# Adaptive-norm block with dilated attention, gated convolution and convolutional gated FFN

A Trainium2 kernel in Tile, and a series of changes to it. Each change is traced through the code, then its result is given.

The kernel keeps 544 tokens as two halves of 272 columns and forms the fp32 products of its large projections from three fp32r matmuls on high and low parts made by `split` on the scalar and vector engines. Weights stream through rotating buffers such as `raw_w`, `whi` and `ghi`, sums build up in PSUM, and attention, convolution and modulation work is interleaved by generators. For the last two tiles of the output projection, the `keep` blocks serve both halves, and the `first` blocks then take over their `ghi` and `glo` slots. Meanwhile `prepare` works through the `prep` queue: `normalized`, `shifted` and `blocks` turn chunks of `x2` into `bhi` and `blo`, the operands of the first FFN products. The framework generates semaphores and slot waits from recorded tile accesses, and `pin` and `issue_after` constrain the issue order.

## The inputs

The reference program's inputs, by name, type and shape:

~~~text
x_prompt: float32 [1, 512, 2048]
x_sample: float32 [8, 4, 2048]
cache_win_k: float32 [1, 8, 2048, 16, 64]
cache_win_v: float32 [1, 8, 2048, 16, 64]
state_conv_a: float32 [1, 8, 30, 1024]
state_ffn_conv: float32 [1, 8, 2, 11264]
c_prompt: float32 [1, 2048]
c_sample: float32 [8, 2048]
norm_mix_g: float32 [1, 2048]
norm_ffn_g: float32 [1, 2048]
w_ada: float32 [1, 2048, 12288]
b_ada: float32 [1, 12288]
w_in: float32 [1, 2048, 5120]
conv_a_w: float32 [1, 31, 1024]
conv_a_b: float32 [1, 1024]
ln_a_g: float32 [1, 1024]
ln_a_b: float32 [1, 1024]
q_norm_g: float32 [1, 64]
k_norm_g: float32 [1, 64]
w_out: float32 [1, 2048, 2048]
w_up: float32 [1, 2048, 11264]
ffn_conv_w: float32 [1, 3, 11264]
ffn_conv_b: float32 [1, 11264]
w_down: float32 [1, 5632, 2048]
~~~

## The kernel

This version passes the check below. Parts that the changes do not touch are left out, as marked.

~~~python
from collections import deque
from contextlib import ExitStack
from functools import partial
from itertools import chain
import numpy as np
import concourse.bass as bass
import concourse.tile as tile
from concourse import mybir
F32 = mybir.dt.float32
F32R = mybir.dt.float32r
AF = mybir.ActivationFunctionType
ALU = mybir.AluOpType
AX = mybir.AxisListType
PSUM = bass.MemoryType.PSUM
P = 128
D = 2048
KT = D // P
SEQ = 512
DB = 8
DT = 4
HALF = 272
HP = 256
HS = 16
N_HEADS = 16
HD = 64
NP = N_HEADS // 2
DC = 1024
CT = DC // P
W_CONV = 31
D_FF = 5632
FT = D_FF // P
UT = 2 * FT
PAST = 2048
EPS = 1e-6
NEG = -1e30
PATTERNS = ((128, 1), (512, 4), (2048, 16))
NOLD = 896
NKEY = NOLD + DB * DT
USEG = 2 + SEQ
UW = USEG + DB * (2 + DT)
UN = UW - 2
CHUNK = 4
NCHUNK = FT // CHUNK
RAW_W = 3
RAW_S = 4
W_BUFS = 5
T_BUFS = 4
QKR = 4
XB = 1
RATE = 2.4
FRATE = 4
TAPS = 3
SIDE2 = 4
PLAN = "h1 a2 h2 a3 h3 a4 h4 a5 h5 a6 a7 h6 m s q7 n v7"
RAW_G = 4
Q = 8
YM = 3
PLAIN = 3
NFIRST = 8
FIRST = ((0, 1), (1, 1), (2, 2), (4, 2), (6, 2), (8, 2), (10, 2), (12, 2), (14, 2))
ADA_STAGES = ([(k, 16 + k, n) for k, n in FIRST] + [(32, 36, 4), (40, 44, 4)] +
              [(48 + k, 64 + k, 4) for k in (0, 4, 8, 12)] + [(80, 84, 4), (88, 92, 4)])
VISITS = ([(f % CHUNK, f + 1 - min(f + 1, CHUNK), min(f + 1, CHUNK), 0 if f == CHUNK else None)
# ... lines 64 to 67 left out
OFF_IDENT, OFF_ONES, OFF_BLK = 0, 128, 256
OFF_HMASK = 384
C_SMALL = 392
C_ROPE = 2 * 2 * HALF
C_PM = 4 * P
C_SM = NKEY
def sample_positions():
    pos = np.arange(PAST)
    keep = (pos >= PAST - 512) | (pos % 16 < DT)
    return pos[keep]
def log_mult(delta):
    m = np.zeros(delta.shape, np.int64)
    for window, dil in PATTERNS:
        m += (delta >= 0) & (delta <= window) & (delta % dil == 0)
    return np.where(m > 0, 8.0 * np.log(np.maximum(m, 1)), NEG).astype(np.float32)
def token_positions():
    s = np.tile(PAST + np.arange(DT), DB // 2)
    return np.concatenate([np.arange(256), s, np.arange(256, 512), s])
def constants():
# ... lines 87 to 96 left out
    rope = np.concatenate([np.tile(cos, (4, 1)), np.tile(np.concatenate([-sin, sin]), (2, 1))], axis=1)
# ... lines 98 to 106 left out
def build(ctx, tc, A):
    nc = tc.nc
    def pool(name, bufs=1, space=None, side=None, to=ctx):
        kw = {"name": name, "bufs": bufs}
        if space is not None:
            kw["space"] = space
        if side is not None:
            kw["side"] = side
        return to.enter_context(tc.tile_pool(**kw))
# ... lines 116 to 123 left out
    def f32(p, shape, name, **kw):
        return p.tile(shape, F32, name=name, **kw)
    def main_ps():
        return ps_main.tile([P, 2, 512], F32, name="acc")
    def halves(t):
        return t[:, :, 0:HALF]
    def pv(t):
        return t[:, :, 0:HP]
    def sv(t):
        return t[:, :, HP:HALF]
    def sv4(t):
        return t[:, :, HP:HALF].rearrange("p c (b t) -> p c b t", t=DT)
    def strided(view, dims):
        return bass.AP(view.tensor, view.offset, [list(view.ap[0])] + dims)
    def per_batch(ap):
        return ap.rearrange("p (c b o) -> p c b o", c=2, o=1).broadcast_to([P, 2, DB // 2, DT])
# ... lines 140 to 162 left out
    def raw_tile():
        return rs.tile([P, 1024], F32, name="raw_s", bufs=RAW_S)
    def load_w(src):
        raw = wp.tile([P, 1024], F32, name="raw_w", bufs=RAW_W)
        ins = nc.sync.dma_start(raw, src).ins
        return raw.rearrange("p (u a m) -> p u a m", u=2, m=P), ins
    def split_w(r3):
        hi = wp.tile([P, 4, P], F32R, name="whi", bufs=3)
        lo = wp.tile([P, 4, P], F32R, name="wlo", bufs=3)
        pace[0] = split(hi, lo, r3)
        return hi, lo
    def at(x, k):
        return [t[:, k] for t in x]
    def mm3(out, whi, wlo, xhi, xlo, start, stop):
        prods = ((whi, xhi), (whi, xlo), (wlo, xhi))
        for i, (w, x) in enumerate(prods):
            for c in range(2):
                nc.tensor.matmul(out[:, c, 0:HALF], lhsT=w, rhs=x[c],
                                 start=start and i == 0, stop=stop and i == 2)
    def mm_unit(out, src, xhi, xlo, k0, start, stop):
        raw, ins = load_w(src)
        for u in range(2):
# ... lines 185 to 190 left out
        return ins
    def mm_pair_unit(outs, src, xhi, xlo, k0, start, stop):
        raw, _ = load_w(src)
        for u in range(2):
            hi, lo = split_w(raw[:, u])
            for a in range(4):
                k = 2 * u + a // 2
                mm3(outs[a % 2], hi[:, a, :], lo[:, a, :], at(xhi, k0 + k), at(xlo, k0 + k),
                    start and k == 0, stop and k == 3)
    def run(*gens):
        for g in gens:
            for _ in g:
                pass
# ... lines 204 to 208 left out
    def tick(n):
        credit[0] = min(credit[0] + n, len(background))
        while credit[0] >= 1:
            credit[0] -= 1
            with tc.issue_after(pace[0]):
                background.popleft()()
    def interleave(main, side, rate):
        due = 0.0
        for n, _ in enumerate(main):
            if n % 2:
                next(pend[0], None)
            due += rate
            while due >= 1.0:
                due -= 1.0
                next(side, None)
    def ada_loads(s, get):
        n = ADA_STAGES[s][2]
        for i in range(KT * n // 4):
            t = get()
            nc.sync.dma_start(t, A[f"w_ada{s}"][i])
            yield t
    def behind(ins, rest):
        with tc.issue_after(ins):
            rest()
    def ada_stage(psp, tmp, s, loaded=None, banks=None):
# ... lines 234 to 236 left out
        ps = banks[0] if banks is not None else psp.tile([P, 512], F32, name="x", bufs=XB)
        loaded = loaded or ada_loads(s, raw_tile)
        def unit(i, t, first, last):
            for k in range(per):
                kt = per * i + k
                for j in range(groups):
                    c = w * (groups * k + j)
                    ins = nc.tensor.matmul(ps[32 * j:32 * j + 9, 0:w], lhsT=silc[:, kt, :], rhs=t[:, c:c + w],
                                           start=first and k == 0, stop=last and k == per - 1).ins
            return ins
# ... lines 247 to 257 left out
        st = tmp.tile([P, 256], F32, name="ast", bufs=1)
# ... lines 259 to 262 left out
        pt = banks[1] if banks is not None else psp.tile([P, 512], F32, name="m")
# ... lines 264 to 267 left out
        for u, t0 in enumerate((t_a, t_b)):
            nc.vector.tensor_tensor(
# ... lines 270 to 272 left out
                op=ALU.add)
    def scale_fold(base, gains, k0, n):
        m = modT[:, base + k0:base + k0 + n, :]
        nc.vector.scalar_tensor_tensor(
            m, m, 1.0, gains[:, k0:k0 + n].rearrange("p (k o) -> p k o", o=1).broadcast_to([P, n, 9]),
            op0=ALU.add, op1=ALU.mult)
    def wtile(tmp):
        return tmp.tile([P, 2, HALF], F32, name="w", bufs=W_BUFS)
    def newton(dst, r, v, tmp, add, mul):
        a = wtile(tmp)
        nc.vector.scalar_tensor_tensor(a, v, add, r, op0=ALU.add, op1=ALU.mult)
        nc.vector.scalar_tensor_tensor(a, a, mul, r, op0=ALU.mult, op1=ALU.mult)
        nc.vector.scalar_tensor_tensor(dst, a, 1.5, r, op0=ALU.add, op1=ALU.mult)
    def rstd_from(ps, n, tmp, dst):
        r = wtile(tmp)
        nc.scalar.activation(r, halves(ps), AF.Ln, bias=eps_t[:, 0:1], scale=1.0 / n)
        nc.scalar.activation(r, r, AF.Exp, scale=-0.5)
        newton(dst, r, halves(ps), tmp, n * EPS, -0.5 / n)
    def sumsq(acc, src, tmp, first):
        if first:
            nc.scalar.activation(acc, src, AF.Square)
        else:
            sq = wtile(tmp)
            nc.scalar.activation(sq, src, AF.Square)
            nc.vector.tensor_tensor(acc, acc, sq, op=ALU.add)
    def ones_sum(ps, w, src, start=True, stop=True):
        for c in range(2):
            nc.tensor.matmul(ps[:, c, 0:HALF], lhsT=w, rhs=src[:, c, :], start=start, stop=stop)
    def modulated(xk, rstd, sc, sh, hi, lo, xn):
        nc.vector.tensor_tensor(xn, xk, rstd, op=ALU.mult)
        nc.scalar.activation(pv(xn), pv(xn), AF.Identity, bias=modT[:, sh, 0:1], scale=modT[:, sc, 0:1])
        nc.vector.tensor_tensor(sv4(xn), sv4(xn), per_batch(modT[:, sc, 1:9]), op=ALU.mult)
        nc.vector.tensor_tensor(sv4(xn), sv4(xn), per_batch(modT[:, sh, 1:9]), op=ALU.add)
        if hi is None:
            return
        for c in range(2):
            split(hi[c], lo[c], xn[:, c])
    def gated_add(dst, ps, gate, tmp):
        nc.vector.scalar_tensor_tensor(pv(dst), pv(ps), modT[:, gate, 0:1], pv(dst),
                                       op0=ALU.mult, op1=ALU.add)
        t = tmp.tile([P, 2, HS], F32, name="tg", bufs=2)
        nc.vector.tensor_tensor(t.rearrange("p c (b t) -> p c b t", t=DT), sv4(ps),
                                per_batch(modT[:, gate, 1:9]), op=ALU.mult)
        nc.vector.tensor_tensor(sv(dst), sv(dst), t, op=ALU.add)
    pinned = [False]
    def pin(ins):
        return tc.keep_in_program_order(ins) if pinned[0] else ins
    def split(hi, lo, src):
        pin(nc.scalar.copy(hi, src))
        return pin(nc.vector.tensor_tensor(lo, src, hi.bitcast(F32), op=ALU.subtract)).ins
    def hl_tiles():
        return tuple(zip(*(hl_half(c) for c in range(2))))
    def hl_half(c):
        return [hlp.tile([P, KT, HALF], F32R, name=f"h{n}{c}") for n in ("hi", "lo")]
    def half_tile():
        return halfp.tile([P, 8, 2, HALF], F32, name="half")
# ... lines 329 to 344 left out
    def qkr_tile():
        return wk.tile([P, 2, HALF], F32, name="qkr", bufs=QKR)
# ... lines 347 to 362 left out
    with tc.issue_after(ins):
        nc.scalar.dma_start(rope, A["c_rope"])
        nc.scalar.dma_start(pm, A["c_pm"])
    def first_tile(t, blocks, k0, n):
        ps = main_ps()
        for a, (hi, lo) in enumerate(blocks):
            mm3(ps, hi, lo, xhi_k(k0 + a), xlo_k(k0 + a), a == 0, a == n - 1)
        if k0 == 0:
            nc.scalar.copy(part[:, t], halves(ps))
        else:
            nc.vector.tensor_tensor(part[:, t], halves(ps), part[:, t], op=ALU.add)
    def xhi_k(k):
        return at(hhi, k)
    def xlo_k(k):
        return at(hlo, k)
    def first_tiles(s, k0, n):
        for g in range(n):
            raw, _ = load_w(A[f"w_in0_{s}"][g])
            for u in range(2):
                hi, lo = split_w(raw[:, u])
                for j in range(4 // n):
                    first_tile((8 // n) * g + (4 // n) * u + j,
                               [(hi[:, n * j + a, :], lo[:, n * j + a, :]) for a in range(n)], k0, n)
                yield
# ... lines 387 to 397 left out
    def qk_tile(src, n, dst_new, hp):
# ... lines 399 to 406 left out
        for c in range(2):
            s_ps = psm.tile([P, 512], F32, name="m")
# ... lines 409 to 423 left out
    def attn_prompt(hp, qr, kr, vt):
        rows = [slice(HD * par, HD * par + HD) for par in range(2)]
        for qi in range(4):
            n = P * (qi + 1)
            shared = qi < 2
            def m_tile():
                return psm.tile([P, 512], F32, name="m")
            def t_tile():
                return wk.tile([P, 512], F32, name="t2k", bufs=T_BUFS)
# ... lines 433 to 444 left out
            for par, s_ps in enumerate(sps):
                p = both[:, 256 * par:256 * par + 256] if shared else t_tile()
                st = wk.tile([P, 3], F32, name="st", bufs=8)
# ... lines 448 to 491 left out
    def q_part(hp):
        src = yield from project(3 * hp)
        early[hp] = qk_tile(src, 0, qs, hp)
    def qk_pair(hp):
        if hp not in early:
            yield from q_part(hp)
        qr = early.pop(hp)
        src = yield from project(3 * hp + 1)
        kr = qk_tile(src, 1, kn, hp)
        nc.scalar.dma_start(A["o_k_p"][hp], pv(kr))
        early[hp] = qr, kr
        heads_qk.add(hp)
    def v_part(hp):
# ... lines 505 to 508 left out
        vt = wk.tile([P, 4, P], F32, name="vt", bufs=1)
        t_ps = psm.tile([P, 512], F32, name="m")
# ... lines 511 to 517 left out
    def qkv(hp):
        return chain(qk_pair(hp), v_part(hp))
    def finish_attention():
        yield from pend[0]
    def ada_rest(stages, psp, tmp):
        for s in stages:
            yield from ada_stage(psp, tmp, s)
    def gate_tile(ps_g):
        sig = wtile(wk)
        sig_ins = nc.scalar.activation(sig, halves(ps_g), AF.Sigmoid).ins
        with tc.issue_after(sig_ins):
            nc.scalar.preload_act_table_set("natural_log_exp_and_others")
        return sig
    def conv_tile(i, ps_v, sig, g_p=None, g_s=None):
        if g_p is None:
            g_p = r2p.tile([P, 30 + SEQ], F32, name="g_p", bufs=2)
            g_s = r2p.tile([P, DB, 30 + DT], F32, name="g_s", bufs=2)
# ... lines 535 to 541 left out
        def win(j):
            return g_p[:, j:j + SEQ].rearrange("p (c n) -> p c n", c=2)
        def tap(j):
            nc.vector.scalar_tensor_tensor(pa, win(j), cw[:, i, j:j + 1], pa, op0=ALU.mult, op1=ALU.add)
        def sample(c):
            pr = wk.tile([P, 4, DT, W_CONV + 1], F32, name="t2k", bufs=T_BUFS)
# ... lines 548 to 572 left out
    def attn_sample(j):
        while not {2 * j, 2 * j + 1} <= heads_qk:
            yield
        qb = r2p.tile([P, DB, 2, 32], F32, name="qb")
# ... lines 577 to 584 left out
        p = r2p.tile([P, NKEY], F32, name="p")
        st = wk.tile([P, 6], F32, name="sst", bufs=2)
        for h in range(2):
            w = hk + 32 * h
            s_ps = psm.tile([P, 512], F32, name="x", bufs=XB)
            for o in range(2):
                for n in range(2):
# ... lines 592 to 596 left out
                    for g in range(4):
                        nc.tensor.matmul(s_ps[32 * g:32 * g + 32, 0:hk], lhsT=qb[:, 2 * g + o, n, :],
                                         rhs=ks[g], start=o == 0 and n == 0, stop=o == 1 and n == 1,
                                         skip_group_check=True)
                    if h:
                        for g in range(4):
                            nc.tensor.matmul(s_ps[32 * g:32 * g + 32, hk:w], lhsT=qb[:, 2 * g + o, n, :],
                                             rhs=kn[:, 2 * j + n].rearrange("p c n -> p (c n)"),
                                             start=False, stop=o == 1 and n == 1, skip_group_check=True)
                yield
            nc.vector.tensor_tensor_reduce(p[:, h * hk:h * hk + w], s_ps[:, 0:w], smk[:, h * hk:h * hk + w], scale=1.0,
# ... lines 608 to 614 left out
        o_ps = psm.tile([P, 512], F32, name="x", bufs=XB)
        for kt in range(8):
            w = P if kt < 7 else 32
            if kt == 4:
                while not {2 * j, 2 * j + 1} <= heads:
                    yield
                vnew = r2p.tile([DB * DT, 1, 256], F32, name="vnew")
                t_ps = psm.tile([P, 512], F32, name="m")
                for n in range(2):
                    nc.tensor.transpose(t_ps[0:32, P * n:P * n + P], vn[:, 2 * j + n].rearrange("p c n -> p (c n)"), ident)
                nc.scalar.copy(vnew[:, 0], t_ps[0:32, 0:256])
            if kt % 4 == 0:
                t_ps = psm.tile([P, 512], F32, name="m")
                for q in range(4):
                    wq = P if kt + q < 7 else 32
                    nc.tensor.transpose(t_ps[0:wq, P * q:P * q + P], p[:, P * (kt + q):P * (kt + q) + wq], ident)
                pT = wk.tile([P, 512], F32, name="t2k", bufs=T_BUFS)
                if kt == 0:
                    nc.scalar.copy(pT, t_ps)
                else:
                    nc.scalar.copy(pT[:, 0:384], t_ps[:, 0:384])
                    nc.scalar.copy(pT[0:32, 384:512], t_ps[0:32, 384:512])
            rhs = []
            for u in range(2):
# ... lines 639 to 644 left out
            for g in range(4):
                c0 = P * (kt % 4) + 32 * g
                nc.tensor.matmul(o_ps[32 * g:32 * g + 32, :], lhsT=pT[0:w, c0:c0 + 32], rhs=rhs[g],
                                 start=kt == 0, stop=kt == 7)
            yield
        om = wk.tile([P, 8, HD], F32, name="t2k", bufs=T_BUFS)
        nc.vector.tensor_tensor(om, o_ps.rearrange("p (h d) -> p h d", d=HD),
                                hmask.rearrange("p (h o) -> p h o", o=1).broadcast_to([P, 8, HD]), op=ALU.mult)
        od = wk.tile([P, HD], F32, name="t2k", bufs=T_BUFS)
        nc.vector.tensor_reduce(od, om.rearrange("p h d -> p d h"), axis=AX.X, op=ALU.add)
        t_ps = psm.tile([P, 512], F32, name="m")
        nc.tensor.transpose(t_ps[0:HD, 0:P], od, ident)
        src = t_ps[0:HD, 0:P].rearrange("p (c b n r t) -> p c b n r t", c=2, n=2, r=2, t=DT)
        for n in range(2):
            for par in range(2):
                nc.scalar.copy(sv4(mixO[HD * par:HD * par + HD, 2 * j + n]), src[:, :, :, n, par, :])
        yield
    mixA = half_tile()
# ... lines 663 to 674 left out
    def stages(a, b):
        return ada_rest(range(len(FIRST) + a, len(FIRST) + b), psm, wk)
    side = chain(stages(0, 2), attn_sample(0), stages(2, 4), attn_sample(1), stages(4, 6), attn_sample(2),
                 stages(6, 7), attn_sample(3))
    ln = {}
    def ln_mean():
        tick(len(background))
        ps = main_ps()
        ones_sum(ps, ones, asum)
        ln["mean"] = wtile(wk)
        nc.scalar.activation(ln["mean"], halves(ps), AF.Copy, scale=-1.0 / DC)
        yield
# ... lines 687 to 696 left out
    def ln_apply():
        for i in range(CT):
            nc.vector.tensor_tensor(mixA[:, i], mixA[:, i], ln["rstd"], op=ALU.mult)
            ins = nc.scalar.activation(mixA[:, i], mixA[:, i], AF.Silu, bias=cw[:, i, W_CONV + 2:W_CONV + 3],
                                       scale=cw[:, i, W_CONV + 1:W_CONV + 2]).ins
        with tc.issue_after(ins):
            nc.scalar.preload_act_table_set("natural_log_exp_and_others")
        yield
    layer_norm = {"m": ln_mean, "s": ln_var, "n": ln_apply}
    steps = {"a": conv_group, "h": qkv, "q": qk_pair, "v": v_part}
    interleave(chain.from_iterable(steps[k[0]](int(k[1])) if len(k) > 1 else layer_norm[k]() for k in PLAN.split()), side, RATE)
    mhi, mlo = hl_tiles()
    def split_mixed(k0, src):
        for i in range(0, 8, 2):
            for c in range(2):
                split(mhi[c][:, k0 + i:k0 + i + 2], mlo[c][:, k0 + i:k0 + i + 2], src[:, i:i + 2, c])
    split_mixed(0, mixA)
    x2 = [half_tile()]
    nc.scalar.dma_start(x2[0], A["xT"][:, 0:8])
    def gated(m, ps, tmp):
        gated_add(x2[m // 8][:, m % 8], ps, G1 + m, tmp)
    def first_pair(h, tmp):
        pss = [main_ps(), main_ps()]
        for q in range(2):
            mm_pair_unit(pss, A["w_out0"][2 * h + q], mhi, mlo, 8 * h + 4 * q, q == 0, q == 1)
            yield
        for j in range(2):
            gated(j, pss[j], tmp)
    def conv_half():
        yield from first_pair(0, wk)
        for m in range(2, 8):
            ps = main_ps()
            mm_unit(ps, A["w_out"][m, 0], mhi, mlo, 0, True, True)
            gated(m, ps, wk)
            yield
    side = chain(finish_attention(), side)
    interleave(conv_half(), side, SIDE2)
    run(side)
    scale_fold(SC2, g_ffn, 0, KT)
    nc.scalar.dma_start(A["o_k_n"], kn)
    nc.scalar.dma_start(A["o_v_n"], vn)
# ... lines 738 to 745 left out
    psf = pool("psf", bufs=4, space=PSUM)
    x2.append(half_tile())
    nc.scalar.dma_start(x2[1], A["xT"][:, 8:16])
    ssum2 = op.tile([P, 2, HALF], F32, name="ssum", bufs=1)
    def finished(m):
        nc.scalar.dma_start(A["o_y"][m], x2[m // 8][:, m % 8])
    def rest():
        yield from first_pair(1, op)
        for m in range(2):
            finished(m)
            sumsq(ssum2, x2[0][:, m], op, m == 0)
        for m in range(2, KT - 2):
            ps = main_ps()
            for h in range(1 if m < 8 else 0, 2):
                yield mm_unit(ps, A["w_out"][m, h], mhi, mlo, 8 * h, h == 0 or m < 8, h == 1)
            gated(m, ps, op)
            finished(m)
            sumsq(ssum2, x2[m // 8][:, m % 8], op, False)
    last_ada = len(FIRST) + 7
    raw_g = deque()
    loads = ada_loads(last_ada, lambda: og.tile([P, 1024], F32, name="raw_g", bufs=RAW_G))
    def loaded():
        while True:
            yield raw_g.popleft()
    ada = ada_stage(psf, op, last_ada, loaded(), [psf.tile([P, 512], F32, name="b") for _ in range(2)])
    for i, ins in enumerate(rest()):
        if ins is not None and i >= 2:
            if i >= 5 and i % 2:
                for _ in range(2):
                    next(ada, None)
            with tc.issue_after(ins):
                t = next(loads, None)
            if t is not None:
                raw_g.append(t)
    run(ada)
    def kept(src):
        hi = og.tile([P, 4, P], F32R, name="ghi", bufs=8)
        lo = og.tile([P, 4, P], F32R, name="glo", bufs=8)
        split(hi, lo, src)
        return hi, lo
    def mm_half(out, hi, lo, xhi, xlo, c, k0, start, stop):
        for a in range(4):
            for q, (w, x) in enumerate(((hi, xhi), (hi, xlo), (lo, xhi))):
                ins = pin(nc.tensor.matmul(out[:, 0:HALF], lhsT=w[:, a], rhs=x[c][:, k0 + a],
                                           start=start and a == 0 and q == 0, stop=stop and a == 3 and q == 2,
                                           skip_group_check=True)).ins
        return ins
    def gated_half(m, c, ps):
        dst = x2[m // 8][:, m % 8, c]
        nc.vector.scalar_tensor_tensor(dst[:, 0:HP], ps[:, 0:HP], modT[:, G1 + m, 0:1], dst[:, 0:HP],
                                       op0=ALU.mult, op1=ALU.add)
        t = op.tile([P, HS], F32, name="th", bufs=2)
        gate = modT[:, G1 + m, 1 + 4 * c:5 + 4 * c].rearrange("p (b o) -> p b o", o=1).broadcast_to([P, DB // 2, DT])
        nc.vector.tensor_tensor(t.rearrange("p (b t) -> p b t", t=DT),
                                ps[:, HP:HALF].rearrange("p (b t) -> p b t", t=DT), gate, op=ALU.mult)
        nc.vector.tensor_tensor(dst[:, HP:HALF], dst[:, HP:HALF], t, op=ALU.add)
    rstd2 = op.tile([P, 2, HALF], F32, name="rstd", bufs=1)
    def squared(m, c, first):
        sq = wtile(op)[:, c]
        nc.scalar.activation(sq, x2[m // 8][:, m % 8, c], AF.Square)
        if first:
            nc.vector.tensor_tensor(ssum2[:, c], ssum2[:, c], sq, op=ALU.add)
        return sq
    def norm_half(c, sq, ins):
        ps = bank()[:, 0:HALF]
        with tc.issue_after(ins):
            nc.tensor.matmul(ps, lhsT=ones, rhs=ssum2[:, c], start=True, stop=False)
            nc.tensor.matmul(ps, lhsT=ones, rhs=sq, start=False, stop=True)
        r, a = wtile(op)[:, c], wtile(op)[:, c]
        nc.scalar.activation(r, ps, AF.Ln, bias=eps_t[:, 0:1], scale=1.0 / D)
        nc.scalar.activation(r, r, AF.Exp, scale=-0.5)
        nc.vector.scalar_tensor_tensor(a, ps, D * EPS, r, op0=ALU.add, op1=ALU.mult)
        nc.vector.scalar_tensor_tensor(a, a, -0.5 / D, r, op0=ALU.mult, op1=ALU.mult)
        nc.vector.scalar_tensor_tensor(rstd2[:, c], a, 1.5, r, op0=ALU.add, op1=ALU.mult)
    def bank():
        return psf.tile([P, 512], F32, name="b")
    def normalized(c, h, j, n):
        x = x2[h][:, j:j + n, c]
        r = rstd2[:, c].rearrange("p (o n) -> p o n", o=1).broadcast_to([P, n, HALF])
        pin(nc.vector.tensor_tensor(x, x, r, op=ALU.mult))
        k = 8 * h + j
        xs = x[:, :, HP:HALF].rearrange("p k (b t) -> p k b t", t=DT)
        for base, alu in ((SC2, ALU.mult), (SH2, ALU.add)):
            m = modT[:, base + k:base + k + n, 1 + 4 * c:5 + 4 * c].rearrange("p k (b o) -> p k b o", o=1)
            pin(nc.vector.tensor_tensor(xs, xs, m.broadcast_to([P, n, DB // 2, DT]), op=alu))
    def shifted(c, h, j, n):
        for i in range(j, j + n):
            k = 8 * h + i
            x = x2[h][:, i, c, 0:HP]
            pin(nc.scalar.activation(x, x, AF.Identity, bias=modT[:, SH2 + k, 0:1], scale=modT[:, SC2 + k, 0:1]))
    def blocks(c, h, j, n):
        k = 8 * h + j
        split(bhi[c][:, k:k + n], blo[c][:, k:k + n], x2[h][:, j:j + n, c])
    def combine(j, n):
        b11, b12, b21, b22 = (x2[h][:, j:j + n, c] for h in range(2) for c in range(2))
        pin(nc.vector.tensor_tensor(b11, b12, b11, op=ALU.subtract))
        yield
        split(T1[0][:, j:j + n], T1[1][:, j:j + n], b11)
        yield
        pin(nc.vector.tensor_tensor(b12, b22, b12, op=ALU.subtract))
        yield
        split(T3[0][:, j:j + n], T3[1][:, j:j + n], b12)
        yield
        pin(nc.vector.tensor_tensor(b22, b22, b11, op=ALU.subtract))
        yield
        split(T2[0][:, j:j + n], T2[1][:, j:j + n], b22)
        yield
        pin(nc.vector.tensor_tensor(b21, b21, b22, op=ALU.subtract))
        yield
    copies = [(n, b, i) for n in "kv" for b in range(DB) for i in range(8)]
    def shift_cache(ins, n=1):
        for _ in range(n):
            if copies:
                name, b, i = copies.pop(0)
                with tc.issue_after(ins):
                    nc.sync.dma_start(
                        A[f"o_{name}_s"][b, i * D2D:(i + 1) * D2D].rearrange("(p f) -> p f", p=P),
                        A[f"cache_{name}"][b, DT * DC + i * D2D:DT * DC + (i + 1) * D2D].rearrange("(p f) -> p f", p=P))
    def mm1(out, whi, wlo, xhi, xlo, start, stop):
        for i, (w, x) in enumerate(((whi, xhi), (whi, xlo), (wlo, xhi))):
            nc.tensor.matmul(out[:, 0:HALF], lhsT=w, rhs=x, start=start and i == 0, stop=stop and i == 2,
                             skip_group_check=True)
    def direct(f, outs, load, step):
        for h in range(2):
            raws = [load(A["w_up"][t, h]) for t in (f, FT + f)]
            shift_cache(raws[1][1])
            for u in range(2):
                for i, (raw, _) in enumerate(raws):
                    hi, lo = split_w(raw[:, u])
                    step(h, u, i)
                    for a in range(4):
                        k = 4 * u + a
                        b1, b2 = at(bhi, 8 * h + k), at(blo, 8 * h + k)
                        for q, (w, x) in enumerate(((hi, b1), (hi, b2), (lo, b1))):
                            for c in range(2):
                                nc.tensor.matmul(outs[i][c][:, 0:HALF], lhsT=w[:, a], rhs=x[c],
                                                 start=h == 0 and k == 0 and q == 0, stop=h == 1 and k == 7 and q == 2,
                                                 skip_group_check=True)
    def halves_of(ts):
        return [[t[:, c] for c in range(2)] for t in ts]
    todo = [(c, h, j, 4) for c in range(2) for h in range(2) for j in (0, 4)]
    prep = deque()
    for n, chunk in enumerate(todo):
        prep.append((normalized, chunk))
        prep.append((shifted, chunk))
        if n:
            prep.append((blocks, todo[n - 1]))
    prep.append((blocks, todo[-1]))
    def prepare(n):
        for _ in range(min(n, len(prep))):
            step, chunk = prep.popleft()
            step(*chunk)
    def first_weights(n):
        h, u, i = n // 4, n // 2 % 2, n % 2
        if not u:
            raws[i] = load_w(A["w_up"][i * FT, h])
            if i:
                shift_cache(raws[i][1])
        return kept(raws[i][0][:, u])
    bhi, blo = [None, None], [None, None]
    keep, first, raws = [], [], [None, None]
    accs = [main_ps(), main_ps()]
    for m in (KT - 2, KT - 1):
        for h in range(2):
            raw, _ = load_w(A["w_out"][m, h])
            keep += [kept(raw[:, u]) for u in range(2)]
    for c in range(2):
        for i, m in enumerate((KT - 2, KT - 1)):
            for h in range(2):
                for u in range(2):
                    n = 4 * i + 2 * h + u
                    hi, lo = keep[n]
                    pinned[0] = bool(c) and n == 0
                    ins = mm_half(accs[c][:, i], hi, lo, mhi, mlo, c, 8 * h + 4 * u, h == 0 and u == 0, h == 1 and u == 1)
                    if c and n == 1:
                        norm_half(0, sq, ins)
                        bhi[0], blo[0] = hl_half(0)
                    if c:
                        first.append(first_weights(n))
                        pinned[0] = True
                        prepare({2: 2, 4: 2, 5: 1, 6: 3}.get(n, 0))
                    pinned[0] = False
            gated_half(m, c, accs[c][:, i])
            sq = squared(m, c, i == 0)
            if c:
                finished(m)
    accs = [main_ps(), main_ps()]
    outs = [[[accs[c][:, i] for c in range(2)] for i in range(2)]]
    pinned[0] = True
    for c in range(2):
        for h in range(2):
            for u in range(2):
                for i in range(2):
                    n = 4 * h + 2 * u + i
                    hi, lo = first[n]
                    if i == 0 and (c or n):
                        prepare(3)
                    ins = mm_half(accs[c][:, i], hi, lo, bhi, blo, c, 8 * h + 4 * u, h == 0 and u == 0, h == 1 and u == 1)
                    if c == 0 and n == 0:
                        norm_half(1, sq, ins)
                        bhi[1], blo[1] = hl_half(1)
    hs.close()
    o2.close()
    o1.close()
    fs = ctx.enter_context(ExitStack())
    hf = pool("hf", to=fs)
    def operand(name):
        return [hf.tile([P, Q, HALF], F32R, name=name + n) for n in ("hi", "lo")]
    T1, T2, T3 = operand("t1"), operand("t2"), operand("t3")
    B11, B21, B22, T4 = ([t[c][:, k:k + 8] for t in (bhi, blo)] for c, k in ((0, 0), (0, 8), (1, 8), (1, 0)))
    fe = pool("fe", to=fs)
    fw = f32(fe, [P, UT, 4], "fw")
    nc.scalar.dma_start(fw, A["ffn_conv"])
    nraw = [0]
    def load_u(src):
        nraw[0] += 1
        if nraw[0] % 5 in (2, 4):
            raw = fe.tile([P, 1024], F32, name="raw_x", bufs=2)
            ins = nc.sync.dma_start(raw, src).ins
            return raw.rearrange("p (u a m) -> p u a m", u=2, m=P), ins
        return load_w(src)
    us = [f32(fe, [P, UW], n, bufs=1) for n in ("usg", "usv")]
    fp = None
    for t in us:
        nc.gpsimd.memset(t[:, 0:2], 0.0)
    def segments(t):
        return t[:, USEG:].rearrange("p (b w) -> p b w", w=2 + DT)
    def open_us(st_in, j):
        for i, t in enumerate(us):
            nc.scalar.copy(segments(t)[:, :, 0:2], st_in[:, 2 * j + i])
    def place(us, c, op, ps, t=None):
        prompt = us[:, 2 + HP * c:2 + HP * (c + 1)]
        sample = us[:, USEG:].rearrange("p (c b w) -> p c b w", c=2, w=2 + DT)[:, c, :, 2:]
        op(prompt, ps[:, 0:HP], t and t[:, 0:HP])
        op(sample, ps[:, HP:HALF].rearrange("p (b t) -> p b t", t=DT),
           t and t[:, HP:HALF].rearrange("p (b t) -> p b t", t=DT))
    def plus(out, ps, t):
        nc.vector.tensor_tensor(out, ps, t, op=ALU.add)
    def copied(out, ps, t):
        nc.scalar.copy(out, ps)
    def state_tile(c):
        st_in = fe.tile([P, 2 * CHUNK, DB, 2], F32, name="st_in", bufs=2)
        nc.scalar.dma_start(st_in, A["state_f"][c])
        return st_in
    def placed(outs, st_in, j):
        open_us(st_in, j)
        for t, out in zip(us, outs):
            for c in range(2):
                place(t, c, copied, out[c])
    def product(out, w, b, start, stop):
        for u in range(2):
            hi, lo = split_w(w[:, u])
            for a in range(4):
                k = 4 * u + a
                mm1(out, hi[:, a], lo[:, a], b[0][:, k], b[1][:, k], start and k == 0, stop and k == 7)
    def part_tile(name, bufs=1):
        return fe.tile([P, HALF], F32, name=name, bufs=bufs)
    def up_weights(f):
        g0, _ = load_u(A["w_up"][f, 0])
        v0, _ = load_u(A["w_up"][FT + f, 0])
        v1, ins = load_u(A["w_up"][FT + f, 1])
        shift_cache(ins)
        s1 = fe.tile([P, 1024], F32, name="sum", bufs=1).rearrange("p (u a m) -> p u a m", u=2, m=P)
        nc.vector.tensor_tensor(s1, v0, v1, op=ALU.add)
        nc.vector.tensor_tensor(v0, g0, v0, op=ALU.subtract)
        return g0, v0, v1, s1
    def up_mm(f, b1, b2, b3):
# ... lines 1013 to 1015 left out
        shift_cache(ins)
        product(b1, a11, B11, True, True)
        p1 = part_tile("p1")
        nc.scalar.copy(p1, b1[:, 0:HALF])
        nc.vector.tensor_tensor(a11, s1, a11, op=ALU.subtract)
        product(b2, a12, B21, True, True)
        nc.vector.tensor_tensor(a12, a12, a11, op=ALU.subtract)
        place(usg, 0, plus, b2, p1)
        product(b1, a11, T2, False, True)
        u2 = part_tile("u2")
        nc.scalar.copy(u2, b1[:, 0:HALF])
        product(b3, s1, T1, True, True)
        p5 = fp.tile([P, HALF], F32, name="p5", bufs=1)
        nc.scalar.copy(p5, b3[:, 0:HALF])
        product(b1, s3, T3, False, True)
        u3 = part_tile("u3")
        nc.scalar.copy(u3, b1[:, 0:HALF])
        place(usv, 1, plus, p5, u3)
        product(b3, a12, B22, False, True)
        place(usg, 1, plus, b3, u2)
        product(b1, a22, T4, False, True)
        place(usv, 0, copied, b1)
    def up_conv(m, us, tails, slot):
        nc.gpsimd.tensor_copy(tails[:, slot, 0, :], us[:, SEQ:SEQ + 2])
        nc.gpsimd.tensor_copy(tails[:, slot, 1:9, :], segments(us)[:, :, DT:DT + 2])
        acc = fp.tile([P, UN], F32, name="ca", bufs=2)
        nc.scalar.activation(acc, us[:, 0:UN], AF.Identity, bias=fw[:, m, 3:4], scale=fw[:, m, 0:1])
        for j in (1, 2):
            nc.vector.scalar_tensor_tensor(acc, us[:, j:j + UN], fw[:, m, j:j + 1], acc, op0=ALU.mult, op1=ALU.add)
        return acc
    acts = {}
    def gated_act(f):
# ... lines 1048 to 1051 left out
        a = fp.tile([P, 2, HALF], F32, name="a", bufs=1)
        nc.vector.tensor_tensor(pv(a), gt[:, 0:SEQ].rearrange("p (c n) -> p c n", c=2),
                                vl[:, 0:SEQ].rearrange("p (c n) -> p c n", c=2), op=ALU.mult)
        def smp(t):
            return strided(t[:, USEG:UN], [[24, 2], [6, 4], [1, DT]])
        nc.vector.tensor_tensor(sv4(a), smp(gt), smp(vl), op=ALU.mult)
        hi = fp.tile([P, 2, HALF], F32R, name="ahi", bufs=5)
        lo = fp.tile([P, 2, HALF], F32R, name="alo", bufs=5)
        split(hi, lo, a)
        acts[f] = [[t[:, c] for c in range(2)] for t in (hi, lo)]
    spare, nym = [], [0]
    def down(v, between=lambda: None):
        g, k0, n, extra = VISITS[v]
        if extra is not None:
            raw, _ = load_u(A["w_downx"][int(extra > 0)])
            xhi, xlo = split_w(raw[:, 0])
        for q in range(2):
            raw, ins = load_u(A["w_down"][v, q])
            if q:
                shift_cache(ins)
            pss = []
            for j in range(2):
                hi, lo = split_w(raw[:, j])
                pss.append(main_ps())
                for k in range(n):
                    ahi, alo = acts[k0 + k]
                    mm3(pss[j], hi[:, k, :], lo[:, k, :], ahi, alo, k == 0, k == n - 1 and extra is None)
                if extra is None:
                    summed(4 * g + 2 * q + j, pss[j])
            for j in range(2 if extra is not None else 0):
                ahi, alo = acts[extra]
                mm3(pss[j], xhi[:, 2 * q + j, :], xlo[:, 2 * q + j, :], ahi, alo, False, True)
                summed(4 * g + 2 * q + j, pss[j])
            if not q:
                between()
    def summed(m, ps):
        nym[0] += 1
        if spare and nym[0] % 2:
            ym = spare[nym[0] // 2 % len(spare)]
        else:
            ym = fp.tile([P, 2, HALF], F32, name="ym", bufs=YM)
        nc.scalar.activation(pv(ym), pv(ps), AF.Copy, scale=modT[:, G2 + m, 0:1])
        nc.vector.tensor_tensor(sv4(ym), sv4(ps), per_batch(modT[:, G2 + m, 1:9]), op=ALU.mult)
        nc.gpsimd.dma_start(A["o_y"][m], ym, accum_op=ALU.add)
    st_in = state_tile(0)
    tails, weights = [None], {}
    def tails_tile():
        tails[0] = fe.tile([P, 2 * CHUNK, 9, 2], F32, name="tails", bufs=2)
# ... lines 1100 to 1102 left out
    def while_sums(h, u, i):
        next(sums, None)
    outs.append([[bank(), bank()] for _ in range(2)])
    direct(1, outs[1], load_u, while_sums)
    def last_sums(h, u, i):
# ... lines 1108 to 1112 left out
        elif u == 0:
            j = 4 * i
            split(T4[0][:, j:j + 4], T4[1][:, j:j + 4], x2[1][:, j:j + 4, 0])
            if i:
                hx.close()
                fp = pool("fp", to=fs, side="right")
                pinned[0] = False
        elif i == 0:
            gated_act(0)
        else:
            weights[PLAIN] = up_weights(PLAIN)
    outs.append(halves_of([main_ps(), main_ps()]))
    direct(2, outs[2], load_u, last_sums)
    for f in range(1, PLAIN):
        placed(outs[f], st_in, f)
        gated_act(f)
    for f in range(PLAIN, FT):
# ... lines 1130 to 1137 left out
        def ahead():
            if f + 1 < FT:
                weights[f + 1] = up_weights(f + 1)
        for v in {3: (0,), 4: (1, 2)}.get(f, (f - 2,))[:-1]:
            down(v)
        if f < FT - 1:
            down({3: 0}.get(f, f - 2), ahead)
    spare.extend(t[:, 0:2 * HALF].rearrange("p (c n) -> p c n", c=2) for t in us)
    spare.append(fe.tile([P, 1024], F32, name="sum", bufs=1)[:, 0:2 * HALF].rearrange("p (c n) -> p c n", c=2))
# ... lines 1147 to 1149 left out
def tok(xp, xs):
    s = xs.reshape(DB * DT, -1)
    return np.concatenate([xp[0:256], s[0:16], xp[256:512], s[16:32]], axis=0)
def untok(y):
    p = np.concatenate([y[0:256], y[272:528]], axis=0)
    s = np.concatenate([y[256:272], y[528:544]], axis=0)
    return p, s
def chan(a, n):
    return np.asarray(a).reshape(n, P).T
def kernel(**inputs):
    import concourse.bacc as _bacc
    from concourse.bass_utils import run_bass_kernel_spmd as _run
    I = {k: np.asarray(v) for k, v in inputs.items()}
    small, rope, pm, sm = constants()
    def units(w, tiles):
        a = w.reshape(2, 8, P, -1, P)
        a = a.transpose(3, 0, 2, 1, 4)
        return np.ascontiguousarray(a[tiles].reshape(len(tiles), 2, P, 8 * P))
# ... lines 1168 to 1176 left out
    qk_g = np.stack([np.tile(np.roll(g, s), 2) for s in (0, HD // 2) for g in (I["q_norm_g"][0], I["k_norm_g"][0])],
                    axis=1)
    def pair_units(w, pairs):
        a = w.reshape(4, 4, P, -1, P)[:, :, :, pairs]
        return np.ascontiguousarray(a.transpose(3, 0, 2, 1, 4, 5).reshape(len(pairs), 4, P, 8 * P))
# ... lines 1182 to 1232 left out
    aps = {k: nc.dram_tensor(k, a.shape, mybir.dt.from_np(a.dtype), kind="ExternalInput").ap()
           for k, a in arrays.items()}
    for k, s in outs.items():
        aps[k] = nc.dram_tensor(k, s, F32, kind="ExternalOutput").ap()
# ... lines 1237 to 1239 left out
    R = {k: np.asarray(r[k]) for k in outs}
    yp, ys = untok(R["o_y"].reshape(D, 2 * HALF).T)
    def heads(a):
        return np.ascontiguousarray(a.reshape(DC, SEQ).T.reshape(1, 1, SEQ, N_HEADS, HD))
    def new_rows(a):
        return a.reshape(2, HD, NP, DB, DT).transpose(3, 4, 2, 0, 1).reshape(DB, DT, N_HEADS, HD)
    def window(old, new):
        return np.concatenate([old.reshape(DB, PAST - DT, N_HEADS, HD), new_rows(new)], axis=1)[None]
# ... lines 1248 to 1258 left out
~~~

## The check

Each version is built for the chip and then run in the instruction-level simulator with its race detector on. The run must end, and the outputs must be finite and agree with the reference within bounds. A version can fail by a data race (a PSUM bank conflict among them), a semaphore race, a deadlock, NaN or inf, wrong values, a read of memory that it has not written, or a refusal by the build. The simulator fills memory that was never written with NaN and refuses most reads of bytes that still belong to an earlier tile. Tile gives a tile its slot at its first write; tiles of one tag take their slots in the order in which the code first writes them, while other ready work may be reordered; a deadlock over slots is found when the kernel is built.

## Change 1, to the kernel above

~~~diff
--- before.py
+++ after.py
@@ -786,9 +786,9 @@
     def mm_half(out, hi, lo, xhi, xlo, c, k0, start, stop):
         for a in range(4):
             for q, (w, x) in enumerate(((hi, xhi), (hi, xlo), (lo, xhi))):
-                ins = pin(nc.tensor.matmul(out[:, 0:HALF], lhsT=w[:, a], rhs=x[c][:, k0 + a],
-                                           start=start and a == 0 and q == 0, stop=stop and a == 3 and q == 2,
-                                           skip_group_check=True)).ins
+                ins = nc.tensor.matmul(out[:, 0:HALF], lhsT=w[:, a], rhs=x[c][:, k0 + a],
+                                       start=start and a == 0 and q == 0, stop=stop and a == 3 and q == 2,
+                                       skip_group_check=True).ins
         return ins
     def gated_half(m, c, ps):
         dst = x2[m // 8][:, m % 8, c]
@@ -905,26 +905,23 @@
     bhi, blo = [None, None], [None, None]
     keep, first, raws = [], [], [None, None]
     accs = [main_ps(), main_ps()]
-    for m in (KT - 2, KT - 1):
-        for h in range(2):
-            raw, _ = load_w(A["w_out"][m, h])
-            keep += [kept(raw[:, u]) for u in range(2)]
     for c in range(2):
         for i, m in enumerate((KT - 2, KT - 1)):
             for h in range(2):
+                raw = None
+                if c == 0:
+                    raw, _ = load_w(A["w_out"][m, h])
                 for u in range(2):
                     n = 4 * i + 2 * h + u
+                    if c == 0:
+                        keep.append(kept(raw[:, u]))
                     hi, lo = keep[n]
-                    pinned[0] = bool(c) and n == 0
                     ins = mm_half(accs[c][:, i], hi, lo, mhi, mlo, c, 8 * h + 4 * u, h == 0 and u == 0, h == 1 and u == 1)
                     if c and n == 1:
                         norm_half(0, sq, ins)
                         bhi[0], blo[0] = hl_half(0)
                     if c:
                         first.append(first_weights(n))
-                        pinned[0] = True
-                        prepare({2: 2, 4: 2, 5: 1, 6: 3}.get(n, 0))
-                    pinned[0] = False
             gated_half(m, c, accs[c][:, i])
             sq = squared(m, c, i == 0)
             if c:
@@ -932,13 +929,14 @@
     accs = [main_ps(), main_ps()]
     outs = [[[accs[c][:, i] for c in range(2)] for i in range(2)]]
     pinned[0] = True
+    prepare(4)
     for c in range(2):
         for h in range(2):
             for u in range(2):
                 for i in range(2):
                     n = 4 * h + 2 * u + i
                     hi, lo = first[n]
-                    if i == 0 and (c or n):
+                    if i == 0:
                         prepare(3)
                     ins = mm_half(accs[c][:, i], hi, lo, bhi, blo, c, 8 * h + 4 * u, h == 0 and u == 0, h == 1 and u == 1)
                     if c == 0 and n == 0:
~~~

The change unpins the matmuls of `mm_half`, loads the `keep` weights inside the `c == 0` pass, and moves all `prepare` calls into the last loop and just before it. Two things are to be checked: whether `blocks` writes each part of `bhi` and `blo` before `mm_half` reads it, and whether every `ghi` and `glo` slot that `first_weights` needs is released by reads that can run earlier.

`prep` holds 24 steps, and `blocks` of chunks 0 to 7 are steps 5, 8, 11, 14, 17, 20, 23 and 24. `prepare(4)` takes four before the last loop. `if i == 0:` then brings the count to 7, 10, 13 and 16 at `c == 0`, n = 0, 2, 4, 6, and to 19, 22 and 24 at `c == 1`, n = 0, 2, 4. `mm_half` needs 5, 8, 11, 14, 17, 20, 23 and 24 at those points and at the last n = 6, so each part is written first. Step 12, the first to read `rstd2[:, 1]`, comes at n = 4, after `norm_half(1, sq, ins)` at n = 0.

`keep` appends block n just before `mm_half` reads `keep[n]` in the `c == 0` pass, so its 8 tiles fill the 8 slots of `ghi` and of `glo`. `first_weights(n)` needs the slot of `keep[n]`. Its last read is the `c == 1` call of `mm_half` directly before, which is unpinned and reads only `keep[n]`, `mhi[1]` and `mlo[1]`. All 8 slots come free in order.

Verdict: it passes the check.

Result: the version passed the check.

## Change 2, on top of change 1

~~~diff
--- before.py
+++ after.py
@@ -905,6 +905,10 @@
     bhi, blo = [None, None], [None, None]
     keep, first, raws = [], [], [None, None]
     accs = [main_ps(), main_ps()]
+    for m in (KT - 2, KT - 1):
+        for h in range(2):
+            raw, _ = load_w(A["w_out"][m, h])
+            keep += [kept(raw[:, u]) for u in range(2)]
     for c in range(2):
         for i, m in enumerate((KT - 2, KT - 1)):
             for h in range(2):
@@ -922,6 +926,9 @@
                         bhi[0], blo[0] = hl_half(0)
                     if c:
                         first.append(first_weights(n))
+                        pinned[0] = True
+                        prepare({2: 2, 4: 2, 5: 1, 6: 2}.get(n, 0))
+                        pinned[0] = False
             gated_half(m, c, accs[c][:, i])
             sq = squared(m, c, i == 0)
             if c:
@@ -929,14 +936,13 @@
     accs = [main_ps(), main_ps()]
     outs = [[[accs[c][:, i] for c in range(2)] for i in range(2)]]
     pinned[0] = True
-    prepare(4)
     for c in range(2):
         for h in range(2):
             for u in range(2):
                 for i in range(2):
                     n = 4 * h + 2 * u + i
                     hi, lo = first[n]
-                    if i == 0:
+                    if i == 0 and n:
                         prepare(3)
                     ins = mm_half(accs[c][:, i], hi, lo, bhi, blo, c, 8 * h + 4 * u, h == 0 and u == 0, h == 1 and u == 1)
                     if c == 0 and n == 0:
~~~

The change adds an up-front load of the `keep` weights beside the one in the loop, moves the first `prepare` calls into the `c == 1` pass, and gives those of the last loop a new condition. Two things are to be checked: whether the `ghi` and `glo` slots suffice for all tiles appended to `keep` and `first`, and whether `blocks` writes each part of `bhi` and `blo` before `mm_half` reads it.

`keep` gets 8 tiles before the loop and 8 more in its `c == 0` pass, and `first` gets 8, so `ghi` and `glo` serve 24 tiles with 8 slots each. `keep[n]` with n from 0 to 7 names only the up-front tiles. No matmul reads the other 8, so each is free once its `split` has ended. The first of them waits for `keep[0]`, last read by the unpinned `mm_half` at `c == 1`, n = 0, which needs none of the extra tiles. The slots suffice.

`prep` holds 24 steps; `blocks` of chunks 0 to 7 are steps 5, 8, 11, 14, 17, 20, 23 and 24. The `c == 1` pass takes 2 + 2 + 1 + 2 = 7. In the last loop `if i == 0 and n:` gives 10, 13 and 16 at `c == 0`, which covers steps 8, 11 and 14.

At `c == 1`, n = 0 no call is made. The count stands at 16 when `mm_half` reads `bhi[1]` for chunk 4, and step 17 is the first write of that `hhi1` tile. The read meets bytes that still belong to an earlier `hhi1` tile.

Verdict: it reads memory that it has not written, or goes out of bounds.

Result: the version read memory that it had not written, or went out of bounds.

~~~text
RuntimeError: Attempt to read data for sbuf tensor hhi1_11923 (id: 1381) accessed memory that's potentially conflicting with
  - hhi1_9420 (line 326, 
~~~

## Change 3, on top of change 1

~~~diff
--- before.py
+++ after.py
@@ -786,9 +786,9 @@
     def mm_half(out, hi, lo, xhi, xlo, c, k0, start, stop):
         for a in range(4):
             for q, (w, x) in enumerate(((hi, xhi), (hi, xlo), (lo, xhi))):
-                ins = nc.tensor.matmul(out[:, 0:HALF], lhsT=w[:, a], rhs=x[c][:, k0 + a],
-                                       start=start and a == 0 and q == 0, stop=stop and a == 3 and q == 2,
-                                       skip_group_check=True).ins
+                ins = pin(nc.tensor.matmul(out[:, 0:HALF], lhsT=w[:, a], rhs=x[c][:, k0 + a],
+                                           start=start and a == 0 and q == 0, stop=stop and a == 3 and q == 2,
+                                           skip_group_check=True)).ins
         return ins
     def gated_half(m, c, ps):
         dst = x2[m // 8][:, m % 8, c]
~~~

The change wraps the matmuls of `mm_half` in `pin`, so they keep program order wherever `pinned[0]` is true. Two things are to be checked: whether every slot and operand that a pinned matmul waits for comes from work that can run before it, and whether the unpinned matmuls of `norm_half(1, sq, ins)` can run before the pinned steps that need `rstd2`.

`pinned[0]` is false through both passes over `keep` and becomes true just before `prepare(4)`, so only the matmuls of the last loop are pinned. They read `first[n]`, whose 8 tiles were written earlier in slots freed by unpinned matmuls on `keep[n]`. Their `accs` are the next pair, whose predecessors are read last by `gated_half`, also earlier. The `prep` count is 7, 10, 13, 16, 19, 22 and 24 at successive `i == 0` points, against `blocks` at 5, 8, 11, 14, 17, 20, 23 and 24, the last two both met by 24. Every wait of a pinned matmul points backwards in the code.

`norm_half(1, sq, ins)` follows the pinned matmuls of `c == 0`, n = 0, i = 0, which need only `first[0]`, `accs[0]` and step 5. Its own matmuls need `ssum2[:, 1]` and `sq`, made earlier by `squared`, and a `b` bank. `ada` holds two, `norm_half(0, sq, ins)` took the third, and this is the fourth of `bufs=4`. The first pinned reader of `rstd2[:, 1]` is step 12, at n = 4, so no circle closes.

Verdict: it passes the check.

Result: the version passed the check.

## Change 4, on top of change 1

~~~diff
--- before.py
+++ after.py
@@ -922,6 +922,9 @@
                         bhi[0], blo[0] = hl_half(0)
                     if c:
                         first.append(first_weights(n))
+                        pinned[0] = True
+                        prepare({2: 2, 4: 2, 5: 1, 6: 2}.get(n, 0))
+                        pinned[0] = False
             gated_half(m, c, accs[c][:, i])
             sq = squared(m, c, i == 0)
             if c:
@@ -929,14 +932,13 @@
     accs = [main_ps(), main_ps()]
     outs = [[[accs[c][:, i] for c in range(2)] for i in range(2)]]
     pinned[0] = True
-    prepare(4)
     for c in range(2):
         for h in range(2):
             for u in range(2):
                 for i in range(2):
                     n = 4 * h + 2 * u + i
                     hi, lo = first[n]
-                    if i == 0:
+                    if i == 0 and (c or n):
                         prepare(3)
                     ins = mm_half(accs[c][:, i], hi, lo, bhi, blo, c, 8 * h + 4 * u, h == 0 and u == 0, h == 1 and u == 1)
                     if c == 0 and n == 0:
~~~

The change moves the first seven `prep` steps into the `c == 1` pass as pinned work and drops `prepare(4)` and the first `prepare(3)`. Two things are to be checked: whether `blocks` writes each part of `bhi` and `blo` before `mm_half` reads it, and whether the slots that `bhi[0]` and `blo[0]` take are released by reads of `mhi` and `mlo` that can run before the pinned steps.

`prep` holds 24 steps, with `blocks` of chunks 0 to 7 at steps 5, 8, 11, 14, 17, 20, 23 and 24. The `c == 1` pass takes 2 + 2 + 1 + 2 = 7. `if i == 0 and (c or n):` then gives 10, 13 and 16 at `c == 0`, n = 2, 4, 6, and 19, 22 and 24 at `c == 1`, n = 0, 2, 4. `mm_half` meets 7 against 5, 10 against 8, 13 against 11, 16 against 14, 19 against 17, 22 against 20, then 24 against 23 and 24. Each part is written before its read.

`hl_half(0)` is called at n = 1, and step 5 first writes `bhi[0]` and `blo[0]` at n = 5. `mm_half` indexes `x[c]`, so the last reads of `mhi[0]` and `mlo[0]` are the `c == 0` matmuls, which are unpinned and wait for no `prep` step. The `first_weights` copies ahead of the pinned steps take their `ghi` and `glo` slots from `keep[n]`, freed by the unpinned matmuls of the `c == 1` pass. Step 1 reads `rstd2[:, 0]` at n = 2, after `norm_half(0, sq, ins)` at n = 1. The early steps reach only tiles 0 to 11 of `x2`, so `finished(14)` and `finished(15)` still store unnormalized sums.

Verdict: it passes the check.

Result: the version passed the check.

## Change 5, to the kernel above

~~~diff
--- before.py
+++ after.py
@@ -833,9 +833,13 @@
             k = 8 * h + i
             x = x2[h][:, i, c, 0:HP]
             pin(nc.scalar.activation(x, x, AF.Identity, bias=modT[:, SH2 + k, 0:1], scale=modT[:, SC2 + k, 0:1]))
-    def blocks(c, h, j, n):
+    def high(c, h, j, n):
         k = 8 * h + j
-        split(bhi[c][:, k:k + n], blo[c][:, k:k + n], x2[h][:, j:j + n, c])
+        pin(nc.scalar.copy(bhi[c][:, k:k + n], x2[h][:, j:j + n, c]))
+    def low(c, h, j, n):
+        k = 8 * h + j
+        pin(nc.vector.tensor_tensor(blo[c][:, k:k + n], x2[h][:, j:j + n, c], bhi[c][:, k:k + n].bitcast(F32),
+                                    op=ALU.subtract))
     def combine(j, n):
         b11, b12, b21, b22 = (x2[h][:, j:j + n, c] for h in range(2) for c in range(2))
         pin(nc.vector.tensor_tensor(b11, b12, b11, op=ALU.subtract))
@@ -884,17 +888,14 @@
     def halves_of(ts):
         return [[t[:, c] for c in range(2)] for t in ts]
     todo = [(c, h, j, 4) for c in range(2) for h in range(2) for j in (0, 4)]
-    prep = deque()
-    for n, chunk in enumerate(todo):
-        prep.append((normalized, chunk))
-        prep.append((shifted, chunk))
-        if n:
-            prep.append((blocks, todo[n - 1]))
-    prep.append((blocks, todo[-1]))
+    todo[0:1] = [(0, 0, 0, 2), (0, 0, 2, 2)]
     def prepare(n):
-        for _ in range(min(n, len(prep))):
-            step, chunk = prep.popleft()
-            step(*chunk)
+        steps = [(high, n - 1), (normalized, n), (low, n - 1), (shifted, n)]
+        if n in (2, 5):
+            steps[1:3] = steps[2:0:-1]
+        for step, i in steps:
+            if 0 <= i < len(todo):
+                step(*todo[i])
     def first_weights(n):
         h, u, i = n // 4, n // 2 % 2, n % 2
         if not u:
~~~

The change splits `blocks` into `high` and `low`, divides the first chunk of `todo`, and makes the argument of `prepare` a chunk index instead of a step count. Two things are to be checked: whether `normalized` reads `rstd2` only after `norm_half` has written it, and whether the existing `prepare` calls take each chunk through its steps exactly once before `mm_half` reads it.

`rstd2` has one writer, the last line of `norm_half`, and its first call stands under `if c and n == 1:`. The call `prepare({2: 2, 4: 2, 5: 1, 6: 3}.get(n, 0))` also runs at n = 0, with argument 0. The old `prepare(0)` took no step. The new one builds its list with index -1 for `high` and `low`, which the range test drops, and index 0 for `normalized`. So `normalized(0, 0, 0, 2)` multiplies `x2[0]` by `rstd2[:, 0]` one iteration before any write of that tile. Its bytes still belong to an earlier tile, and the read is refused.

The arguments over n = 0 to 7 are 0, 0, 2, 0, 2, 1, 3, 0, and the last loop passes 3 seven times. `todo` now has 9 chunks, 0 to 8. Chunk 0 is normalized four times, chunk 1 passes `high` before it is normalized, and chunks 4 to 8 are never touched, so `bhi[1]` is still unwritten when `mm_half` reads it. These faults come later in program order than the read of `rstd2` at n = 0.

Verdict: it reads memory that it has not written, or goes out of bounds.

Result: the version read memory that it had not written, or went out of bounds.

~~~text
RuntimeError: Attempt to read data for sbuf tensor rstd_11519 (id: 1306) accessed memory that's potentially conflicting with
  - p_9111 (line 585, 
~~~
